# A change to a kernel

A Trainium2 kernel in raw Bass. Each change is traced through the code before it is run; then its result is given, and at the end why.

## The inputs

From the reference program:

~~~python
D_MODEL = 1024
BATCH = 1
SEQ = 1024
DEPTH = 1
CTX_LEN = 256
GRID_W = 64
MIX_WIDTH = D_MODEL
POOL_WIDTH = MIX_WIDTH // 2
POOL_GROUPS = 4
POOL_GROUP_W = POOL_WIDTH // POOL_GROUPS
POOL_WINDOWS = (2, 4, 8, 16)
GLA_WIDTH = MIX_WIDTH - POOL_WIDTH
GLA_HEADS = 4
GLA_DV = GLA_WIDTH // GLA_HEADS
GLA_DK = GLA_DV // 2
GLA_QK = GLA_HEADS * GLA_DK
GATE_RANK = 16
GATE_NORM = 16.0
CHUNK = 32
N_EXPERTS = 16
N_GROUPS = 4
EXPERTS_PER_GROUP = N_EXPERTS // N_GROUPS
TOP_K = 2
D_EXPERT = D_MODEL // 2
MOE_BLOCK = 128
N_MOD = 6
EPS = 1e-6
IN_SPLITS = (POOL_WIDTH, POOL_WIDTH + GLA_QK, POOL_WIDTH + 2 * GLA_QK,
             POOL_WIDTH + 2 * GLA_QK + GLA_WIDTH, POOL_WIDTH + 2 * GLA_QK + 2 * GLA_WIDTH)
IN_WIDTH = IN_SPLITS[-1] + 2 * GATE_RANK
kernel_name = "hybrid_pool_gla_moe_prefix_dit"
_drawn_inputs = setup_inputs
def setup_inputs(seed: int = 0) -> dict:
    key = jax.random.key(seed)
    ks = jax.random.split(key, 22)
    nrm = lambda kk, shape, scale: scale * jax.random.normal(kk, shape, jnp.float32)
    return {
        "x": nrm(ks[0], (BATCH, SEQ, D_MODEL), 1.0),
        "c": nrm(ks[1], (BATCH, D_MODEL), 1.0),
        "ctx": nrm(ks[2], (BATCH, CTX_LEN, D_MODEL), 1.0),
        "c_ctx": nrm(ks[3], (D_MODEL,), 1.0),
        "w_mod": nrm(ks[4], (DEPTH, D_MODEL, N_MOD * D_MODEL), 0.5 * D_MODEL ** -0.5),
        "b_mod": nrm(ks[5], (DEPTH, N_MOD * D_MODEL), 0.02),
        "norm1": 1.0 + nrm(ks[6], (DEPTH, D_MODEL), 0.05),
        "norm2": 1.0 + nrm(ks[7], (DEPTH, D_MODEL), 0.05),
        "w_in": nrm(ks[8], (DEPTH, D_MODEL, IN_WIDTH), D_MODEL ** -0.5),
        "w_gk2": nrm(ks[9], (DEPTH, 2, GATE_RANK, GLA_QK), GATE_RANK ** -0.5),
        "b_gk": nrm(ks[10], (DEPTH, 2, GLA_QK), 0.5),
        "w_pool": nrm(ks[11], (DEPTH, POOL_GROUPS, POOL_GROUP_W, POOL_GROUP_W), POOL_GROUP_W ** -0.5),
        "pool_scale": 1.0 + nrm(ks[12], (DEPTH, POOL_WIDTH), 0.1),
        "gla_gain": 1.0 + nrm(ks[13], (DEPTH, GLA_DV), 0.05),
        "w_out": nrm(ks[14], (DEPTH, MIX_WIDTH, D_MODEL), MIX_WIDTH ** -0.5),
        "w_router": nrm(ks[15], (D_MODEL, N_EXPERTS), D_MODEL ** -0.5),
        "router_bias": nrm(ks[16], (N_EXPERTS,), 0.01),
        "w1": nrm(ks[17], (DEPTH, N_EXPERTS, D_MODEL, D_EXPERT), D_MODEL ** -0.5),
        "w3": nrm(ks[18], (DEPTH, N_EXPERTS, D_MODEL, D_EXPERT), D_MODEL ** -0.5),
        "w2": nrm(ks[19], (DEPTH, N_EXPERTS, D_EXPERT, D_MODEL), D_EXPERT ** -0.5),
        "norm_f": 1.0 + nrm(ks[20], (D_MODEL,), 0.05),
    }
def setup_inputs(seed=0):
    import zlib
    import numpy as np
    out = dict(_drawn_inputs(seed))
    spreads = {}
    factors = {'ctx': 4.025, 'c_ctx': 4.714, 'gla_gain': 3.256}
    for name, (base, spread) in spreads.items():
        noise = np.random.default_rng([zlib.crc32(name.encode()), seed]).standard_normal(out[name].shape)
        drawn = base * np.exp(spread * noise) if base else spread * noise
        out[name] = __import__('jax').numpy.asarray(drawn.astype(out[name].dtype))
    for name, factor in factors.items():
        out[name] = (out[name] * factor).astype(out[name].dtype)
    return out
~~~

## The kernel

This version passes the check below. Parts that the changes do not touch are left out, as marked.

~~~python
from contextlib import ExitStack
import numpy as np
import concourse.bass as bass
from concourse import mybir
F32 = mybir.dt.float32
I32 = mybir.dt.int32
F32R = mybir.dt.float32r
ALU = mybir.AluOpType
ACT = mybir.ActivationFunctionType
AX = mybir.AxisListType
P = 128
D = 1024
KC = D // P
NX = 8
NCT = 2
NT = NX + NCT
N_MOD = 6
EPS = 1e-6
GRID_W = 64
GRID_H = NX * P // GRID_W
WINDOWS = (2, 4, 8, 16)
NG = len(WINDOWS)
HALF = 512
HEADS = 4
DV = 128
DK = 64
QK = HEADS * DK
RANK2 = 32
GATE_NORM = 16.0
COL_U, COL_Q, COL_V, COL_G, COL_R = 0, HALF, HALF + 2 * QK, 2 * HALF + 2 * QK, 3 * HALF + 2 * QK
MID = P // 2
NE = 16
NGR = 4
MAXB = 31
NB = MAXB + 1
UNIT = KC * HALF
BIG = 1.0e30
def box_inverse_counts():
    out = np.zeros((NG, GRID_H + GRID_W), np.float32)
    for g, w in enumerate(WINDOWS):
        for base, n in ((0, GRID_H), (GRID_H, GRID_W)):
            i = np.arange(n)
            count = np.clip(i + w - w // 2, 0, n) - np.clip(i - w // 2, 0, n)
            out[g, base:base + n] = (1.0 / count).astype(np.float32)
    return out.reshape(1, -1)
def hybrid_block(nc, x, c, ctx_in, c_ctx, w_mod, b_mod, norm1, norm2, w_in, w_gk2, b_gk, w_pool,
                 pool_scale, gla_gain, w_out, w_router, router_bias, w1, w3, w2, norm_f, inv_counts, out):
    with ExitStack() as stack:
        def sb(name, shape, dt=F32):
            return stack.enter_context(nc.sbuf_tensor(name, shape, dt))
        def sem(name):
            return stack.enter_context(nc.semaphore(name))
        ARENA = 49152
        with nc.sbuf_tensor("arena", [P, ARENA], F32) as arena:
            pass
        def at(off, pattern=None, n=None, **dims):
            v = arena[:, off:off + n]
            return v.rearrange(pattern, **dims) if pattern else v
        RING = 2
        LATE = RING
        O_HX = RING * UNIT
        O_S = O_HX + KC * NT * P
# ... lines 63 to 65 left out
        O_F = O_S + NX * HALF
        O_Q = O_F + 4096
        qdec = at(O_Q, "p (t d a i) -> p t d a i", NX * HALF, t=NX, d=2, a=2)
        O_K = O_Q + NX * HALF
        kdec = at(O_K, "p (t d a i) -> p t d a i", NT * HALF, t=NT, d=2, a=2)
        O_V = O_K + NT * HALF
        vals = at(O_V, "p (t n) -> p t n", NT * HALF, t=NT)
        O_G = O_V + NT * HALF
        gate = at(O_G, "p (t n) -> p t n", NX * HALF, t=NX)
        O_U = O_G + NX * HALF
        uT = at(O_U, "p (g t) -> p g t", NG * NX * P, g=NG)
        rows = at(O_K, "p (s n) -> p s n", NT * D, s=NT)
        absl = at(O_G, "p (s n) -> p s n", 1024, s=2)
        minl = at(O_G + 1024, "p (s n) -> p s n", 1024, s=2)
# ... lines 80 to 101 left out
        PLACES = 4
# ... lines 103 to 114 left out
        O_E = O_U
# ... lines 116 to 127 left out
        nfb = at(7 * D, None, D)
        ident = sb("ident", [P, P])
        mask = sb("mask", [P, 2, P])
        tri = sb("tri", [P, 2, P + 1])
# ... lines 132 to 137 left out
        silu_c = sb("silu_c", [P, KC, 2])
        mod = sb("mod", [P, 2, KC, 2])
        a1 = sb("a1", [P, KC, 2])
        stat = sb("stat", [P, 4 * NT + 8])
# ... lines 142 to 148 left out
        ost = sb("ost", [P, 12])
        wp = sb("wp", [P, NG, P])
        icnt = sb("icnt", [P, NG, GRID_H + GRID_W])
        w_rt = sb("w_rt", [P, KC, NE])
        bias_b = sb("bias_b", [P, NE])
        ps = stack.enter_context(nc.psum_tensor("ps", [P, 8, 512], F32))
        hx_dram = nc.dram_tensor("hx_rows", [NX * P, D], F32).ap()
        x_dram = nc.dram_tensor("x_rows", [NX * P, D], F32).ap()
        y_dram = nc.dram_tensor("y_rows", [NB * P, D], F32).ap()
        m_dram = nc.dram_tensor("mod_rows_dram", [8, HALF], F32).ap()
        names = """consts small_loaded small_turned small_ready silu_ready mod_used mod_row mod_turned mod_added mod_ready
            macc_ready mrow_done mrow_ready m_chain n2_loaded bmod_loaded mrow_stored bcast_loaded g2_loaded nf_loaded
            ss_ready pow_ready scaled turned hx_a hx_v
            rw_loaded gk_loaded r_done rT_ready lg_done lg_min lg_exp lg_ln sp_ready cum_done cum_read
            proj_done ev_a ev_v pool_w_loaded
            kt_done kt_ready kv_done state_step state_saved s_chain
            sc_done sc_masked s_summed o_done osq_ready oss_ready opow_ready on_ready og_ready ot_done mixg_ready
            box_chain pooled mixp_done mixp_ready
            y_done gated x2_ready ss2_ready pow2_ready hx2_ready hx2_turned hx2T_ready logit_done rl_ready rl_turned rl_out sig_ready
            r_chain route_ready rank_done slots_done table_ready
            tok_ready tok_seen high_seen high_seen_pool split_seen load_seen w3b_split gathered x_turned xh_ready xT_ready l1a l1b l1c silu_done hid_a hid_b hta htb
            hTh_a hTh_b hT_a hT_b
            l2_done y_filled x2_stored y_ready
            fin_add fss_ready fpow_ready fout_ready""".split()
        S = {n: sem(n) for n in names}
        row_loaded = [sem(f"row_loaded{t}") for t in range(NT)]
        ring_loaded = [sem(f"ring_loaded{i}") for i in range(RING + 1)]
        hx2_stored, y_stored, fin_loaded, x2_back, stored = (
            [sem(f"{n}{i}") for i in range(2)]
            for n in ("hx2_stored", "y_stored", "fin_loaded", "x2_back", "stored"))
        w_loaded, w_high, w_split = ([sem(f"{n}_{w}") for w in ("w1", "w3", "w2")] for n in ("w_loaded", "w_high", "w_split"))
        def link(eng, chain, ins):
            name, count = chain
            count[0] += 1
            ins.then_inc(S[name], 1)
            eng.wait_ge(S[name], count[0])
        wmod_v = w_mod[0].rearrange("(k p) n -> p k n", p=P)
        win_v = w_in[0].rearrange("(k p) n -> p k n", p=P)
        wout_v = w_out[0].rearrange("(k p) n -> p k n", p=P)
        units = ([(("mod", j), j % 2) for j in range(4)] + [(("v", 0), 0), (("u", 0), 1)] + [(("mod", j), LATE) for j in range(4, 9)]
                 + [(("qk", 0), 0)] + [(("mod", j), LATE) for j in range(9, 12)] + [(("g", 0), 1), (("out", 0), 0), (("out", 1), 1)])
        unit_slot = dict(units)
        unit_turn = {u: [v for v, at_slot in units if at_slot == slot].index(u) for u, slot in units}
        def unit_src(u):
            kind, j = u
            if kind == "mod":
                return wmod_v[:, :, j * HALF:(j + 1) * HALF]
            if kind == "out":
                return wout_v[:, :, j * HALF:(j + 1) * HALF]
            col = {"v": COL_V, "qk": COL_Q, "g": COL_G, "u": COL_U}[kind]
            return win_v[:, :, col:col + HALF]
        def unit_used(u):
            if u[0] == "mod" and u[1] < 4:
                return S["mod_used"], u[1] + 1
            if u[0] == "mod":
                return S["macc_ready"], u[1] - 3
            last = {"v": ("v", NT - 1), "qk": ("q", 1, 1), "g": ("g", NX - 1), "u": ("u", NG - 1, 1)}[u[0]]
            return S["proj_done"], group_no[last] + 1
        def unit_ready(eng, u):
            eng.wait_ge(ring_loaded[unit_slot[u]], 16 * (unit_turn[u] + 1))
            return ring[unit_slot[u]]
        tok_groups = [(0, 4), (4, 4), (8, 2)]
        groups = ([("v", t) for t in range(NT)] + [("u", p, g) for p in range(NG) for g in range(2)]
                  + [("k", a, g) for g in range(3) for a in range(2)] + [("q", a, g) for g in range(2) for a in range(2)]
                  + [("g", t) for t in range(NX)])
        PB = 4
        evac = {}
        na = nv = 0
        for n, g in enumerate(groups):
            on_act = g[0] == "g" or (g[0] == "v" and g[1] % 2 == 0) or (g[0] == "u")
            if on_act:
                na += 1
                evac[n] = ("ev_a", na)
            else:
                nv += 1
                evac[n] = ("ev_v", nv)
        group_no = {g: n for n, g in enumerate(groups)}
        def evacuated(g):
            s, v = evac[group_no[g]]
            return S[s], v
        def steps():
            fwd = [NX, NX + 1] + list(range(NX))
            bwd = [NX + 1, NX] + list(range(NX - 1, -1, -1))
            return list(zip(fwd, bwd))
        NTE = NX * NE
        rt = {}
        rt_at = O_U
        for n, shape in dict(s=[NX, NE], sbias=[NX, NE], hi=[32, 2], lo=[32, 2], t1=[32, 1], t2=[32, 1],
                             gm=[NX, 1], geq=[NX, NGR], goh=[NX, NGR], mb=[NX, NE], mx=[NX, 1], eq=[NX, NE],
                             oh1=[NX, NE], oh2=[NX, NE], sel=[4 + NX, NE], pre=[4 + NX, NE], pre2=[4 + NX, NE], tot=[1, NE],
                             nbl=[1, NE], cb=[1, NE + 8], cb2=[1, NE + 8], base=[1, NE], rank=[NX, NE],
                             s12=[2, NX], ssum=[NX, 1], wk=[2, NX], dest=[2, NX],
                             blkf=[2, NX], posf=[2, NX], prior=[NX, 2 * NGR]).items():
# ... lines 242 to 260 left out
        T_E, T_PLACE, T_NEW, T_NB = 0, NB, 4 * NB, 5 * NB
        block = stack.enter_context(nc.Block())
        @block.sync
        def _(sp):
            sp.dma_start(small_rows[0:8, :], c.rearrange("o (k p) -> (o k) p", p=P)).then_inc(S["small_loaded"], 16)
            sp.dma_start(small_rows[8:16, :], c_ctx.rearrange("(k p) -> k p", p=P)).then_inc(S["small_loaded"], 16)
            sp.dma_start(small_rows[16:24, :], norm1.rearrange("o (k p) -> (o k) p", p=P)).then_inc(S["small_loaded"], 16)
            sp.dma_start(small_rows[24:32, :], norm2.rearrange("o (k p) -> (o k) p", p=P)).then_inc(S["small_loaded"], 16)
            sp.dma_start(small_rows[32:80, :], b_mod.rearrange("o (k p) -> (o k) p", p=P)).then_inc(S["small_loaded"], 16)
            sp.dma_start(small_rows[80:84, :], pool_scale.rearrange("o (k p) -> (o k) p", p=P)).then_inc(S["small_loaded"], 16)
            sp.dma_start(small_rows[84:85, :], gla_gain).then_inc(S["small_loaded"], 16)
            for n, (u, slot) in enumerate(units):
                before = [v for v, at_slot in units[:n] if at_slot == slot]
                if before:
                    sp.wait_ge(*unit_used(before[-1]))
                sp.dma_start(ring[slot], unit_src(u)).then_inc(ring_loaded[slot], 16)
            def load_expert(e, turn, first=False):
                for j, w in enumerate((w1, w3, w2)):
                    n = 3 * turn + j
                    if first and n < 2:
                        sp.wait_ge(S["y_done"], 2 * (NX - 1) + j + 1)
                    elif first and n == 2:
                        sp.wait_ge(S["y_filled"], 16 * 2 * NX)
                        sp.wait_ge(S["x2_stored"], 16 * NX)
                        sp.wait_ge(S["hx2_ready"], NX)
                    elif not (first and n == 3):
                        if j == 2:
                            sp.wait_ge(w_split[1], e)
                            sp.sem_inc(S["split_seen"], 1)
                            sp.wait_ge(S["w3b_split"], e)
                        else:
                            sp.wait_ge(w_split[(j + 2) % 3], 2 * e - (2 if j == 0 else 0))
                        sp.sem_inc(S["split_seen"], 1)
                    if not (first and turn == 0):
                        sp.wait_ge(w_loaded[j], 16 * e)
                    k = KC if j < 2 else 4
                    sp.dma_start(raw[:, (n % PLACES) * UNIT:][:, 0:UNIT].rearrange("p (k n) -> p k n", k=k),
                                 w[0, bass.ds(e, 1)].rearrange("o (k p) n -> p (o k) n", p=P)).then_inc(w_loaded[j], 16)
            for e in range(PLACES):
                load_expert(e, e, first=True)
            with sp.Fori(1, NE // PLACES) as group:
                for turn in range(PLACES):
                    load_expert(group * PLACES + turn, turn)
            for done, count in ((w_split[0], 2 * NE), (w_split[1], NE), (S["w3b_split"], NE), (w_split[2], 2 * NE)):
                sp.wait_ge(done, count)
            for t in range(NX):
                sp.dma_start(x2[:, t, :], x_dram[t * P:(t + 1) * P, :]).then_inc(x2_back[t % 2], 16)
                if t % 2 == 1:
                    for par in range(2):
                        sp.wait_ge(x2_back[par], 16 * (t // 2 + 1))
            for t in range(NX):
                sp.wait_ge(S["fout_ready"], t + 1)
                sp.dma_start(out[0, t * P:(t + 1) * P, :], fin[:, t % 2, :]).then_inc(stored[t % 2], 16)
            for par in range(2):
                sp.wait_ge(stored[par], 16 * NX // 2)
        @block.gpsimd
        def _(pool):
            cc = ("consts", [0])
            link(pool, cc, pool.memset(ident[:, :], 0.0))
            link(pool, cc, pool.memset(mask[:, :, :], 1.0))
            link(pool, cc, pool.memset(tri[:, :, :], -1.0 / GATE_NORM))
            link(pool, cc, pool.memset(midc[:, :], 0.0))
            link(pool, cc, pool.memset(ones[:, :], 1.0))
            link(pool, cc, pool.memset(strict[:, :], 1.0))
            link(pool, cc, pool.memset(expo[:, :], -0.5))
            link(pool, cc, pool.memset(rT[32:33, :], 1.0))
            link(pool, cc, pool.memset(w_gk[0:32, :, :], 0.0))
            link(pool, cc, pool.iota(iota_p[:, :], pattern=[[1, P]], base=0, channel_multiplier=0,
                      allow_small_or_imprecise_dtypes=True))
            link(pool, cc, pool.iota(iota_e[:, :], pattern=[[-1, NE]], base=NE, channel_multiplier=0,
                      allow_small_or_imprecise_dtypes=True))
            link(pool, cc, pool.iota(tokid[:, :], pattern=[[P, NX]], base=0, channel_multiplier=1,
                      allow_small_or_imprecise_dtypes=True))
            link(pool, cc, pool.iota(thresh[:, :], pattern=[[P, KC]], base=0, channel_multiplier=0,
                      allow_small_or_imprecise_dtypes=True))
            link(pool, cc, pool.affine_select(out=ident[:, :], in_=ident[:, :], compare_op=ALU.not_equal, fill=1.0, base=0,
                               pattern=[[-1, P]], channel_multiplier=1))
            for m in (mask, tri[:, :, 0:P]):
                link(pool, cc, pool.affine_select(out=m[:, 0, :], in_=m[:, 0, :], compare_op=ALU.is_ge, fill=0.0, base=0,
                                   pattern=[[1, P]], channel_multiplier=-1))
                link(pool, cc, pool.affine_select(out=m[:, 1, :], in_=m[:, 1, :], compare_op=ALU.is_ge, fill=0.0, base=0,
                                   pattern=[[-1, P]], channel_multiplier=1))
            link(pool, cc, pool.affine_select(out=strict[:, :], in_=strict[:, :], compare_op=ALU.is_gt, fill=0.0, base=0,
                               pattern=[[1, P]], channel_multiplier=-1))
            link(pool, cc, pool.memset(midc[0:MID, 0:1], -1.0 / GATE_NORM))
            link(pool, cc, pool.memset(midc[MID:P, 1:2], -1.0 / GATE_NORM))
            for d in range(2):
                link(pool, cc, pool.tensor_scalar(tri[:, d, 0:P], tri[:, d, 0:P], midc[:, d:d + 1], None, ALU.subtract))
                link(pool, cc, pool.tensor_copy(tri[:, d, P:P + 1], midc[:, d:d + 1]))
            for d in range(2):
                pool.dma_start(w_gk[16 * d:16 * d + 16, d, :], w_gk2[0, d]).then_inc(S["gk_loaded"], 16)
            pool.dma_start(w_gk[32:33, :, :], b_gk).then_inc(S["gk_loaded"], 16)
            pool.dma_start(w_r[:, :, :], win_v[:, :, COL_R:COL_R + RANK2]).then_inc(S["rw_loaded"], 16)
            pool.dma_start(wp[:, :, :], w_pool[0].rearrange("g c n -> c g n")).then_inc(S["pool_w_loaded"], 16)
            pool.dma_start(icnt[:, :, :].rearrange("p g n -> p (g n)"),
                           inv_counts.partition_broadcast(P)).then_inc(S["pool_w_loaded"], 16)
            pool.dma_start(w_rt[:, :, :], w_router.rearrange("(k p) e -> p k e", p=P)).then_inc(S["pool_w_loaded"], 16)
            pool.dma_start(bias_b[:, :], router_bias.rearrange("(o e) -> o e", o=1).partition_broadcast(P))\
                .then_inc(S["pool_w_loaded"], 16)
            for t in range(NT):
                pool.wait_ge(S["ss_ready"], t + 1)
                pool.tensor_scalar(stat[:, NT + t:NT + t + 1], stat[:, t:t + 1], 1.0 / D, EPS, ALU.mult, ALU.add)\
                    .then_inc(S["box_chain"], 1)
                pool.wait_ge(S["box_chain"], t + 1)
                pool.tensor_tensor(stat[:, 2 * NT + t:2 * NT + t + 1], stat[:, NT + t:NT + t + 1], expo[:, 0:1], ALU.pow)\
                    .then_inc(S["pow_ready"], 1)
                pool.wait_ge(S["pow_ready"], t + 1)
            for i in range(8):
                pool.dma_start(bmod_row, b_mod[:, (4 + i) * HALF:(5 + i) * HALF]).then_inc(S["bmod_loaded"], 16)
                if i in (4, 5):
                    pool.dma_start(norm2_row, norm2[:, (i - 4) * HALF:(i - 3) * HALF]).then_inc(S["n2_loaded"], 16)
                pool.wait_ge(S["mrow_ready"], i + 1)
                pool.dma_start(m_dram[i:i + 1, :], mrow).then_inc(S["mrow_stored"], 16)
            bc = ("box_chain", [NT])
            for t in range(NX + 1):
                if t < NX:
# ... lines 377 to 402 left out
            def gather(b):
                pool.tensor_copy(block_tok[:, :], slot_tok[:, bass.ds(b, 1)]).then_inc(S["tok_ready"], 1)
                pool.wait_ge(S["tok_ready"], b + 1)
                pool.sem_inc(S["tok_seen"], 1)
                pool.indirect_dma_start(out=xg, out_offset=None, in_=hx_dram,
                                        in_offset=bass.IndirectOffsetOnAxis(ap=block_tok[:, :], axis=0))\
                    .then_inc(S["gathered"], 16)
# ... lines 410 to 422 left out
                            gather(b + 2)
                        with pool.If(new > 0):
                            half = slice(UNIT // 2, UNIT)
                            pool.wait_ge(w_high[1], 2 * e + 4)
                            pool.sem_inc(S["high_seen_pool"], 1)
                            pool.tensor_tensor(w3l[:, half], raw[:, bass.ds(place3 * UNIT + UNIT // 2, UNIT // 2)],
                                               w3h[:, half].bitcast(F32), ALU.subtract).then_inc(S["w3b_split"], 1)
                            pool.wait_ge(S["w3b_split"], e + 2)
                            for k in range(2):
                                part = slice(k * UNIT // 2, (k + 1) * UNIT // 2)
                                pool.wait_ge(w_high[2], 2 * e + (k + 3))
                                pool.sem_inc(S["high_seen_pool"], 1)
                                pool.tensor_tensor(w2l[:, part], raw[:, bass.ds(place2 * UNIT + k * (UNIT // 2), UNIT // 2)],
                                                   w2h[:, part].bitcast(F32), ALU.subtract).then_inc(w_split[2], 1)
                                pool.wait_ge(w_split[2], 2 * e + (k + 3))
            for par in range(2):
                pool.wait_ge(y_stored[par], 16 * NB // 2 + 16)
            for t in range(NX):
                if t >= 2:
                    pool.wait_ge(S["fin_add"], 2 * (t - 1))
                for k, buf in enumerate((y1, y2)):
                    pool.indirect_dma_start(out=buf[:, t % 2, :], out_offset=None, in_=y_dram,
                                            in_offset=bass.IndirectOffsetOnAxis(ap=desti[:, k, t:t + 1], axis=0))\
                        .then_inc(fin_loaded[t % 2], 16)
                if t >= 1:
                    pool.wait_ge(S["fss_ready"], t)
                    link(pool, bc, pool.tensor_scalar(stat[:, NT + t - 1:NT + t], stat[:, t - 1:t], 1.0 / D, EPS, ALU.mult, ALU.add))
                    pool.tensor_tensor(stat[:, 2 * NT + t - 1:2 * NT + t], stat[:, NT + t - 1:NT + t], expo[:, 0:1], ALU.pow)\
                        .then_inc(S["fpow_ready"], 1)
                    pool.wait_ge(S["fpow_ready"], t)
            t = NX
            pool.wait_ge(S["fss_ready"], t)
            link(pool, bc, pool.tensor_scalar(stat[:, NT + t - 1:NT + t], stat[:, t - 1:t], 1.0 / D, EPS, ALU.mult, ALU.add))
            pool.tensor_tensor(stat[:, 2 * NT + t - 1:2 * NT + t], stat[:, NT + t - 1:NT + t], expo[:, 0:1], ALU.pow)\
                .then_inc(S["fpow_ready"], 1)
        @block.scalar
        def _(act):
            def row_src(t):
                return x[0, t * P:(t + 1) * P, :] if t < NX else ctx_in[0, (t - NX) * P:(t - NX + 1) * P, :]
            for t in range(NT):
                act.dma_start(rows[:, t, :], row_src(t)).then_inc(row_loaded[t], 16)
            act.wait_ge(S["small_ready"], 1)
            act.activation(silu_c[:, :, :], small[:, 0:16].rearrange("p (w k) -> p k w", w=2), ACT.Silu)\
                .then_inc(S["silu_ready"], 1)
            for t in range(NT):
                act.wait_ge(row_loaded[t], 16)
                act.activation(sq0, rows[:, t, :], ACT.Square, accum_out=stat[:, t:t + 1])\
                    .then_inc(S["ss_ready"], 1)
                act.wait_ge(S["ss_ready"], t + 1)
            for j in range(4):
                act.wait_ge(S["mod_used"], j + 1)
                act.activation(mod_rows[:, j * HALF:(j + 1) * HALF], ps[0:2, 4 + j, :], ACT.Copy).then_inc(S["mod_row"], 1)
            act.wait_ge(S["mod_ready"], 2)
            for t in range(NT):
                which = 0 if t < NX else 1
                act.wait_ge(S["turned"], t + 1)
                for k in range(4, KC):
                    ins = act.activation(hxT[:, k, t * P:(t + 1) * P], ps[:, 2 * (t % 2) + 1, (k - 4) * P:(k - 3) * P],
                                         ACT.Identity, bias=mod[:, 0, k, which:which + 1], scale=a1[:, k, which:which + 1])
                ins.then_inc(S["hx_a"], 1)
            def ev(n):
                act.wait_ge(S["proj_done"], n + 1)
            def decays(t):
                act.wait_ge(S["lg_min"], 2 * (t + 1))
                act.activation(absl[:, t % 2, :], absl[:, t % 2, :], ACT.Exp, scale=-1.0).then_inc(S["lg_exp"], 1)
                act.wait_ge(S["lg_exp"], t + 1)
                act.activation(absl[:, t % 2, :], absl[:, t % 2, :], ACT.Ln, bias=1.0).then_inc(S["lg_ln"], 1)
            def decay_exp(t):
                act.wait_ge(S["cum_done"], t + 1)
                for d in range(2):
                    cum = ps[:, 5 + d, 0:2 * (P + 1)].rearrange("p (a i) -> p a i", a=2)
                    if t < NX:
                        act.activation(qdec[:, t, d], cum[:, :, 0:P], ACT.Exp)
                    act.activation(kdec[:, t, d], cum[:, :, 0:P], ACT.Exp, scale=-1.0)
                    end = P - 1 if d == 0 else 0
                    act.activation(dec2[:, t, d, :], cum[:, :, end], ACT.Exp)
                    ins = act.activation(dec1[:, t, d, :], cum[:, :, P], ACT.Exp)
                ins.then_inc(S["cum_read"], 1)
            decays(0)
            for t in range(NT):
                if t + 1 < NT:
                    decays(t + 1)
                if t % 2 == 0:
                    n = group_no[("v", t)]
# ... lines 507 to 529 left out
            for t in range(NX):
                act.dma_start(x2[:, t, :], row_src(t)).then_inc(row_loaded[t], 16)
            for first, dst in ((0, g1b), (4, a2b), (2, s2b)):
                act.dma_start(dst, m_dram[first:first + 2, :].rearrange("(o k) p -> o (k p)", o=1).partition_broadcast(P))\
                    .then_inc(S["bcast_loaded"], 16)
            def turned_out(u, h):
                act.wait_ge(S["hx2_turned"], 2 * u + h + 1)
                if h == 0 and u >= 1:
                    act.wait_ge(S["logit_done"], u)
                act.activation(hx2T[:, h * HALF:(h + 1) * HALF], ps[:, 7, :], ACT.Copy).then_inc(S["hx2T_ready"], 1)
            def mixed_pool(g):
                for h in range(2):
                    act.wait_ge(S["mixp_done"], 2 * g + h + 1)
                    act.activation(uT[:, g, h * HALF:(h + 1) * HALF], ps[:, 5 + h, :], ACT.Copy,
                                   scale=small[:, 80 + g:81 + g]).then_inc(S["mixp_ready"], 1)
# ... lines 545 to 581 left out
            act.dma_start(g2b, m_dram[6:8, :].rearrange("(o k) p -> o (k p)", o=1).partition_broadcast(P))\
                .then_inc(S["g2_loaded"], 16)
            def high(j, base, halves=(0, 1)):
                for k in halves:
                    part = slice(k * UNIT // 2, (k + 1) * UNIT // 2)
                    act.activation(w_hi[j][:, part], raw[:, bass.ds(base + k * (UNIT // 2), UNIT // 2)], ACT.Copy).then_inc(w_high[j], 1)
            for j in range(2):
                act.wait_ge(w_loaded[j], 16)
# ... lines 590 to 594 left out
            def turn_out(b):
                act.wait_ge(S["x_turned"], b + 1)
                act.activation(xTh[:, :], ps[:, 0:2, :].rearrange("p h n -> p (h n)"), ACT.Copy).then_inc(S["xh_ready"], 1)
# ... lines 598 to 641 left out
        def _(dve):
            dve.wait_ge(S["small_turned"], 1)
            dve.tensor_copy(small[:, :], ps[:, 7, 0:85]).then_inc(S["small_ready"], 1)
            for t in range(NT):
                dve.wait_ge(S["pow_ready"], t + 1)
                dve.tensor_scalar(rows[:, t, :], rows[:, t, :], stat[:, 2 * NT + t:2 * NT + t + 1], None, ALU.mult)\
                    .then_inc(S["scaled"], 1)
            dve.wait_ge(S["mod_turned"], 1)
            b_cols = small[:, 32:80].rearrange("p (s k) -> p s k", s=N_MOD)
            for w in range(2):
                dve.tensor_tensor(mod[:, 0:2, :, w], ps[:, 4, 0:32].rearrange("p (s k w) -> p s k w", s=2, w=2)[:, :, :, w],
                                  b_cols[:, 0:2, :], ALU.add).then_inc(S["mod_added"], 1)
            dve.wait_ge(S["mod_added"], 2)
            for w in range(2):
                dve.scalar_tensor_tensor(out=a1[:, :, w], in0=mod[:, 1, :, w], scalar=1.0, in1=small[:, 16:24],
                                         op0=ALU.add, op1=ALU.mult).then_inc(S["mod_ready"], 1)
            dve.wait_ge(S["mod_ready"], 2)
            for t in range(NT):
                which = 0 if t < NX else 1
                dve.wait_ge(S["turned"], t + 1)
                for k in range(4):
                    ins = dve.tensor_scalar(hxT[:, k, t * P:(t + 1) * P], ps[:, 2 * (t % 2), k * P:(k + 1) * P],
                                            a1[:, k, which:which + 1], mod[:, 0, k, which:which + 1], ALU.mult, ALU.add)
                ins.then_inc(S["hx_v"], 1)
            for g, (t0, n) in enumerate(tok_groups):
# ... lines 667 to 670 left out
            def late_sum(i):
                w = unit_ready(dve, ("mod", 4 + i))
                for k in range(KC):
                    if k == 0:
                        ins = dve.tensor_scalar(macc, w[:, k, :], silu_c[:, k, 0:1], None, ALU.mult)
                    else:
                        ins = dve.scalar_tensor_tensor(out=macc, in0=w[:, k, :], scalar=silu_c[:, k, 0:1],
                                                       in1=macc, op0=ALU.mult, op1=ALU.add)
                    if k < KC - 1:
                        link(dve, mc, ins)
                ins.then_inc(S["macc_ready"], 1)
            def late_row(i):
                dve.wait_ge(S["mrow_done"], i + 1)
                dve.wait_ge(S["bmod_loaded"], 16 * (i + 1))
                if i >= 1:
                    dve.wait_ge(S["mrow_stored"], 16 * i)
                ins = dve.tensor_tensor(mrow, ps[0:1, 7, :], bmod_row, ALU.add)
                if i in (4, 5):
                    link(dve, mc, ins)
                    dve.wait_ge(S["n2_loaded"], 16 * (i - 3))
                    ins = dve.scalar_tensor_tensor(out=mrow, in0=mrow, scalar=1.0,
                                                   in1=norm2_row, op0=ALU.add, op1=ALU.mult)
                ins.then_inc(S["mrow_ready"], 1)
            def min_and_abs(t):
                dve.wait_ge(S["lg_done"], t + 1)
                dve.tensor_scalar(minl[:, t % 2, :], ps[:, 4, :], 0.0, None, ALU.min).then_inc(S["lg_min"], 1)
                dve.wait_ge(S["lg_min"], 2 * t + 1)
                dve.scalar_tensor_tensor(out=absl[:, t % 2, :], in0=minl[:, t % 2, :], scalar=-2.0, in1=ps[:, 4, :],
                                         op0=ALU.mult, op1=ALU.add).then_inc(S["lg_min"], 1)
# ... lines 700 to 808 left out
            def residual(u, h):
                cols = slice(h * HALF, (h + 1) * HALF)
                dve.wait_ge(S["y_done"], 2 * u + h + 1)
                dve.tensor_tensor(hx2[:, u % 2, cols], ps[:, 5 + h, :], g1b[:, cols], ALU.mult).then_inc(S["gated"], 1)
                dve.wait_ge(S["gated"], 2 * u + h + 1)
                dve.tensor_tensor(x2[:, u, cols], x2[:, u, cols], hx2[:, u % 2, cols], ALU.add).then_inc(S["x2_ready"], 1)
            for t in range(NX + 1):
# ... lines 816 to 825 left out
                if t >= 1:
                    if u == 0:
                        dve.wait_ge(S["bcast_loaded"], 48)
                    dve.wait_ge(row_loaded[u], 32)
                    if u >= 2:
                        dve.wait_ge(hx2_stored[u % 2], 16 * (u // 2))
# ... lines 832 to 853 left out
            R = rt
# ... lines 855 to 861 left out
            G = R["sbias"].rearrange("p t (g j) -> p (t g) j", j=4)
# ... lines 863 to 870 left out
            def first_best(oh, values, eq, weights, shape):
                v(dve.tensor_reduce(R["mx"], values, AX.X, ALU.max))
                v(dve.tensor_tensor(eq, values, R["mx"].broadcast_to(shape), ALU.is_equal))
                v(dve.tensor_tensor(eq, eq, weights.unsqueeze(1).broadcast_to(shape), ALU.mult))
                v(dve.tensor_reduce(R["mx"], eq, AX.X, ALU.max))
                v(dve.tensor_tensor(oh, eq, R["mx"].broadcast_to(shape), ALU.is_equal))
# ... lines 877 to 905 left out
            for sh in (1, 2, 4, 8):
                v(dve.tensor_tensor(cb2[:, 8:], cb[:, 8:], cb[:, 8 - sh:8 + NE - sh], ALU.add))
                cb, cb2 = cb2, cb
            first = R["base"].rearrange("p o e -> p (o e)")
            v(dve.tensor_tensor(first, cb[:, 8:], nbl, ALU.subtract))
            def tables():
                v(dve.tensor_copy(tabs[:, T_NB:T_NB + 1], cb[:, 8 + NE - 1:8 + NE]))
                v(dve.tensor_tensor(cmpb, iota_p[:, 0:NB].unsqueeze(2).broadcast_to([P, NB, NE]),
                                    cb[:, 8:].unsqueeze(1).broadcast_to([P, NB, NE]), ALU.is_ge))
                v(dve.tensor_reduce(ebf[:, :], cmpb, AX.X, ALU.add))
                v(dve.tensor_scalar(ebf[:, :], ebf[:, :], float(NE - 1), None, ALU.min))
                v(dve.tensor_copy(tabs[:, T_E:T_E + NB], ebf[:, :]))
                for j in range(3):
                    v(dve.tensor_scalar(tabs[:, T_PLACE + j * NB:T_PLACE + (j + 1) * NB], ebf[:, :], 3.0, 3.0 + j, ALU.mult, ALU.add))
                place = tabs[:, T_PLACE:T_PLACE + 3 * NB]
                v(dve.tensor_scalar(place, place, PLACES - 1, None, ALU.bitwise_and))
                v(dve.tensor_tensor(tabs[:, T_NEW:T_NEW + NB - 1], ebf[:, 1:NB], ebf[:, 0:NB - 1], ALU.subtract))
            v(dve.scalar_tensor_tensor(out=R["rank"], in0=R["base"].broadcast_to([P, NX, NE]), scalar=float(P), in1=R["rank"],
                                       op0=ALU.mult, op1=ALU.add))
            for k, oh in enumerate(("oh1", "oh2")):
# ... lines 926 to 946 left out
            def turn_out(b):
                dve.wait_ge(S["xh_ready"], b + 1)
                dve.tensor_tensor(xTl[:, :], ps[:, 0:2, :].rearrange("p h n -> p (h n)"), xTh[:, :].bitcast(F32), ALU.subtract)\
                    .then_inc(S["xT_ready"], 1)
            def low(j, base, e, k):
                part = slice(k * UNIT // 2, (k + 1) * UNIT // 2)
                dve.wait_ge(w_high[j], 2 * e + (k + 1))
                dve.sem_inc(S["high_seen"], 1)
                dve.tensor_tensor(w_lo[j][:, part], raw[:, bass.ds(base + k * (UNIT // 2), UNIT // 2)],
                                  w_hi[j][:, part].bitcast(F32), ALU.subtract).then_inc(w_split[j], 1)
            turn_out(0)
# ... lines 958 to 969 left out
                        dve.tensor_tensor(hid[:, 0:256], hsil[:, 0:256], ps[:, 3, 0:256], ALU.mult).then_inc(S["hid_a"], 1)
                        dve.wait_ge(S["hTh_a"], b + 1)
                        dve.tensor_tensor(hTl[:, 0:256], ps[:, 5, 0:256], hTh[:, 0:256].bitcast(F32), ALU.subtract).then_inc(S["hT_a"], 1)
                        dve.wait_ge(S["l1c"], b + 1)
                        dve.tensor_tensor(hid[:, 256:512], hsil[:, 256:512], ps[:, 4, 0:256], ALU.mult).then_inc(S["hid_b"], 1)
                        with dve.If(new > 0):
                            low(0, place[0] * UNIT, e + 1, 0)
                        dve.wait_ge(S["hTh_b"], b + 1)
                        dve.tensor_tensor(hTl[:, 256:512], ps[:, 5, 256:512], hTh[:, 256:512].bitcast(F32), ALU.subtract).then_inc(S["hT_b"], 1)
                        turn_out(b + 1)
                        with dve.If(new > 0):
                            low(0, place[0] * UNIT, e + 1, 1)
                        dve.wait_ge(S["l2_done"], b + 1)
                        dve.wait_ge(y_stored[s], 16 * pair + 16)
                        for h in range(2):
                            cols = slice(h * HALF, (h + 1) * HALF)
                            dve.scalar_tensor_tensor(out=ysb[:, s, cols], in0=ps[:, 6 + h, :], scalar=slot_w[:, bass.ds(b, 1)],
                                                     in1=g2b[:, cols], op0=ALU.mult, op1=ALU.mult).then_inc(S["y_ready"], 1)
                        with dve.If(new > 0):
                            low(1, place[1] * UNIT, e + 1, 0)
            for t in range(NX + 1):
                if t < NX:
                    dve.wait_ge(fin_loaded[t % 2], 32 * (t // 2 + 1))
                    dve.wait_ge(x2_back[t % 2], 16 * (t // 2 + 1))
                    for k, buf in enumerate((y1, y2)):
                        dve.tensor_tensor(x2[:, t, :], x2[:, t, :], buf[:, t % 2, :], ALU.add).then_inc(S["fin_add"], 1)
                        dve.wait_ge(S["fin_add"], 2 * t + k + 1)
                if t >= 1:
                    u = t - 1
                    dve.wait_ge(S["fpow_ready"], u + 1)
                    if u == 0:
                        dve.wait_ge(S["nf_loaded"], 16)
                    if u >= 2:
                        dve.wait_ge(stored[u % 2], 16 * (u // 2))
                    dve.scalar_tensor_tensor(out=fin[:, u % 2, :], in0=x2[:, u, :], scalar=stat[:, 2 * NT + u:2 * NT + u + 1],
                                             in1=nfb, op0=ALU.mult, op1=ALU.mult).then_inc(S["fout_ready"], 1)
        @block.tensor
        def _(pe):
            pe.wait_ge(S["small_loaded"], 16 * 7)
            pe.wait_ge(S["consts"], 23)
            pe.transpose(ps[:, 7, 0:85], small_rows[:, :], ident[0:85, 0:85]).then_inc(S["small_turned"], 1)
            def turn_rows(t):
                pe.wait_ge(S["scaled"], t + 1)
                if t >= 2:
                    pe.wait_ge(S["hx_a"], t - 1)
                    pe.wait_ge(S["hx_v"], t - 1)
                for k in range(KC):
                    ins = pe.transpose(ps[:, 2 * (t % 2) + k // 4, (k % 4) * P:(k % 4 + 1) * P],
                                       rows[:, t, k * P:(k + 1) * P], ident[:, :])
                ins.then_inc(S["turned"], 1)
            def modulation(j):
                w = unit_ready(pe, ("mod", j))
                if j == 3:
                    pe.wait_ge(S["small_ready"], 1)
                for k in range(KC):
                    ins = pe.matmul(ps[0:2, 4 + j, :], silu_c[:, k, :], w[:, k, :], start=(k == 0), stop=(k == KC - 1))
                ins.then_inc(S["mod_used"], 1)
            def turn_mod(j):
                pe.wait_ge(S["mod_row"], j + 1)
                for m in range(4):
                    col = 8 * j + 2 * m
                    ins = pe.transpose(ps[:, 4, col:col + 2], mod_rows[:, j * HALF + m * P:j * HALF + (m + 1) * P], ident[0:2, 0:2])
                if j == 3:
                    ins.then_inc(S["mod_turned"], 1)
            turn_rows(0)
            turn_rows(1)
            pe.wait_ge(S["silu_ready"], 1)
            for j in range(4):
                modulation(j)
                if j >= 1:
                    turn_mod(j - 1)
            turn_mod(3)
            for t in range(2, NT):
                turn_rows(t)
            pe.wait_ge(S["rw_loaded"], 16)
            for g, (t0, n) in enumerate(tok_groups):
                pe.wait_ge(S["hx_a"], NT)
                pe.wait_ge(S["hx_v"], NT)
                for k in range(KC):
                    ins = pe.matmul(ps[0:32, g, 0:n * P], w_r[:, k, :], hxT[:, k, t0 * P:(t0 + n) * P],
                                    start=(k == 0), stop=(k == KC - 1))
                ins.then_inc(S["r_done"], 1)
            pe.wait_ge(S["rT_ready"], 3)
            pe.wait_ge(S["gk_loaded"], 48)
            def proj(n):
                g = groups[n]
                if n >= PB:
                    s, v = evac[n - PB]
                    pe.wait_ge(S[s], v)
                bank = n % PB
                if g[0] in "vg":
                    w = unit_ready(pe, (g[0], 0))
                    for k in range(KC):
                        ins = pe.matmul(ps[:, bank, :], hxT[:, k, g[1] * P:(g[1] + 1) * P], w[:, k, :],
                                        start=(k == 0), stop=(k == KC - 1))
                else:
                    kind, a, gr = g
                    w = unit_ready(pe, ("u" if kind == "u" else "qk", 0))
                    col = {"q": 0, "k": QK, "u": 0}[kind] + a * P
                    t0, m = tok_groups[gr]
                    for k in range(KC):
                        ins = pe.matmul(ps[:, bank, 0:m * P], w[:, k, col:col + P], hxT[:, k, t0 * P:(t0 + m) * P],
                                        start=(k == 0), stop=(k == KC - 1))
                ins.then_inc(S["proj_done"], 1)
            def logits(t):
                if t >= 1:
                    pe.wait_ge(S["lg_min"], 2 * t)
                pe.matmul(ps[:, 4, :], rT[:, t * P:(t + 1) * P], w_gk[:, :, :].rearrange("p d n -> p (d n)"),
                          start=True, stop=True).then_inc(S["lg_done"], 1)
            def cumulate(t):
                pe.wait_ge(S["sp_ready"], t + 1)
                if t >= 1:
                    pe.wait_ge(S["cum_read"], t)
                for d in range(2):
                    for a in range(2):
                        col = (2 * d + a) * P
                        ins = pe.matmul(ps[:, 5 + d, a * (P + 1):(a + 1) * (P + 1)], spl[:, t % 2, col:col + P], tri[:, d, :],
                                        start=True, stop=True)
                ins.then_inc(S["cum_done"], 1)
            def late_turn(i):
                pe.wait_ge(S["macc_ready"], i + 1)
                if i >= 1:
                    pe.wait_ge(S["mrow_ready"], i)
                pe.matmul(ps[0:1, 7, :], ones[:, 0:1], macc, start=True, stop=True).then_inc(S["mrow_done"], 1)
# ... lines 1094 to 1106 left out
            def turn_k(n):
                pe.wait_ge(S["ev_v"], nv)
                for d in range(2):
                    for a in range(2):
                        ins = pe.transpose(ps[:, 4, (2 * d + a) * P:(2 * d + a + 1) * P], kdec[:, steps()[n][d], d, a, :], ident[:, :])
                ins.then_inc(S["kt_done"], 1)
            turn_k(0)
# ... lines 1114 to 1133 left out
            def mix_pooled(g):
                pe.wait_ge(S["pooled"], g + 1)
                for h in range(2):
                    if g >= 1:
                        pe.wait_ge(S["mixp_ready"], 2 * (g - 1) + h + 1)
                    pe.matmul(ps[:, 5 + h, :], wp[:, g, :], uT[:, g, h * HALF:(h + 1) * HALF], start=True, stop=True)\
                        .then_inc(S["mixp_done"], 1)
            def scores(t):
                if t >= 1:
                    pe.wait_ge(S["sc_masked"], 2 * t)
                for h in range(2):
                    r = slice(DK * h, DK * h + DK)
                    for d in range(2):
                        for a in range(2):
                            ins = pe.matmul(ps[:, h, (2 * d + a) * P:(2 * d + a + 1) * P], kdec[r, t, d, a, :], qdec[r, t, d, a, :],
                                            start=True, stop=True)
                ins.then_inc(S["sc_done"], 1)
# ... lines 1151 to 1163 left out
            def turn_outputs(t):
                pe.wait_ge(S["og_ready"], t + 1)
                if t >= 1:
                    pe.wait_ge(S["mixg_ready"], t)
                for h in range(HEADS):
                    ins = pe.transpose(ps[:, 4, h * P:(h + 1) * P], onorm[:, h * DV:(h + 1) * DV], ident[:, :])
                ins.then_inc(S["ot_done"], 1)
            def project_out(t, h):
                w = unit_ready(pe, ("out", h))
                if h == 0:
                    pe.wait_ge(S["mixg_ready"], t + 1)
                    if t == 0:
                        pe.wait_ge(S["mixp_ready"], 2 * NG)
                if t >= 1:
                    pe.wait_ge(S["gated"], 2 * (t - 1) + h + 1)
                for k in range(KC):
                    m = uT[:, k, t * P:(t + 1) * P] if k < NG else gate[:, t, (k - NG) * P:(k - NG + 1) * P]
                    ins = pe.matmul(ps[:, 5 + h, :], m, w[:, k, :], start=(k == 0), stop=(k == KC - 1))
                ins.then_inc(S["y_done"], 1)
            def turn_normed(u, h):
                if h == 0:
                    pe.wait_ge(S["hx2_ready"], u + 1)
                    if u >= 1:
                        pe.wait_ge(S["rl_out"], u)
                else:
                    pe.wait_ge(S["hx2T_ready"], 2 * u + 1)
                for k in range(4):
                    ins = pe.transpose(ps[:, 7, k * P:(k + 1) * P], hx2[:, u % 2, (4 * h + k) * P:(4 * h + k + 1) * P], ident[:, :])
                ins.then_inc(S["hx2_turned"], 1)
            def router(u):
                pe.wait_ge(S["hx2T_ready"], 2 * u + 2)
                for k in range(KC):
                    ins = pe.matmul(ps[0:NE, 7, 0:P], w_rt[:, k, :], hx2T[:, k * P:(k + 1) * P],
                                    start=(k == 0), stop=(k == KC - 1))
                ins.then_inc(S["logit_done"], 1)
            def turn_logits(u):
                pe.wait_ge(S["rl_ready"], u + 1)
                pe.transpose(ps[:, 7, P:P + NE], rlT[:, :], ident[0:NE, 0:NE]).then_inc(S["rl_turned"], 1)
            for t in range(NX + 2):
                if t < NX:
# ... lines 1204 to 1239 left out
            def turn_block(b):
                pe.wait_ge(S["gathered"], 16 * b + 16)
                for k in range(KC):
                    ins = pe.transpose(ps[:, k // 4, (k % 4) * P:(k % 4 + 1) * P], xg[:, k * P:(k + 1) * P], ident[:, :])
                ins.then_inc(S["x_turned"], 1)
            def product(out_ap, parts, lhs, w_parts, cols, start, stop):
                for n, (l, w) in enumerate(((0, 0), (0, 1), (1, 0))):
                    ins = pe.matmul(out_ap, parts[l][:, lhs], w_parts[w][:, cols], start=start and n == 0, stop=stop and n == 2)
                return ins
            turn_block(0)
            with pe.Fori(0, NB // 2) as pair:
                i = pair * 2
                for s in range(2):
                    with pe.If(i + s < nb):
# ... lines 1254 to 1263 left out
                        for q, done in enumerate(("l1b", "l1c")):
                            for k in range(KC):
# ... lines 1266 to 1270 left out
                                if q == 1 and k == 3:
                                    pe.wait_ge(S["hid_a"], b + 1)
                                    for m in range(2):
                                        h_ins = pe.transpose(ps[:, 5, m * P:(m + 1) * P], hid[:, m * P:(m + 1) * P], ident[:, :])
                                    h_ins.then_inc(S["hta"], 1)
                            ins.then_inc(S[done], 1)
# ... lines 1277 to 1279 left out
                        for k in range(4):
# ... lines 1281 to 1288 left out
                            if k == 0:
                                pe.wait_ge(S["hid_b"], b + 1)
                                for m in range(2):
                                    h_ins = pe.transpose(ps[:, 5, (2 + m) * P:(3 + m) * P], hid[:, (2 + m) * P:(3 + m) * P], ident[:, :])
                                h_ins.then_inc(S["htb"], 1)
                        ins.then_inc(S["l2_done"], 1)
_INS = ["x", "c", "ctx", "c_ctx", "w_mod", "b_mod", "norm1", "norm2", "w_in", "w_gk2", "b_gk", "w_pool",
        "pool_scale", "gla_gain", "w_out", "w_router", "router_bias", "w1", "w3", "w2", "norm_f"]
_OUT = (1, NX * P, D)
def kernel(**inputs):
# ... lines 1299 to 1305 left out
    for name, a in values:
        arrays[f"in_{name}_dram"] = a
        args.append(nc.dram_tensor(f"in_{name}_dram", a.shape, _mybir.dt.from_np(a.dtype), kind="ExternalInput").ap())
    args.append(nc.dram_tensor("out_dram", _OUT, F32, kind="ExternalOutput").ap())
# ... lines 1310 to 1313 left out
~~~

## The check

Each version is built for the chip and then run in the instruction-level simulator with its race detector on. The run must end, and the outputs must be finite and agree with the reference within bounds. A version can fail by a data race, a semaphore race, a deadlock, NaN or inf, wrong values, a read of memory that it has not written, or a refusal by the build. The simulator fills memory that was never written with NaN and refuses most reads of bytes that still belong to an earlier tile.

## Change 1, to the kernel above

~~~diff
--- before.py
+++ after.py
@@ -185,8 +185,9 @@
         wmod_v = w_mod[0].rearrange("(k p) n -> p k n", p=P)
         win_v = w_in[0].rearrange("(k p) n -> p k n", p=P)
         wout_v = w_out[0].rearrange("(k p) n -> p k n", p=P)
-        units = ([(("mod", j), j % 2) for j in range(4)] + [(("v", 0), 0), (("u", 0), 1)] + [(("mod", j), LATE) for j in range(4, 9)]
-                 + [(("qk", 0), 0)] + [(("mod", j), LATE) for j in range(9, 12)] + [(("g", 0), 1), (("out", 0), 0), (("out", 1), 1)])
+        units = ([(("mod", 0), 0), (("mod", 1), 1), (("mod", 2), LATE), (("mod", 3), 0), (("v", 0), 1), (("u", 0), 0)]
+                 + [(("mod", j), LATE) for j in range(4, 9)] + [(("qk", 0), 1)] + [(("mod", j), LATE) for j in range(9, 12)]
+                 + [(("g", 0), 0), (("out", 1), 1), (("out", 0), 0)])
         unit_slot = dict(units)
         unit_turn = {u: [v for v, at_slot in units if at_slot == slot].index(u) for u, slot in units}
         def unit_src(u):
@@ -317,6 +318,8 @@
         def _(pool):
             cc = ("consts", [0])
             link(pool, cc, pool.memset(ident[:, :], 0.0))
+            link(pool, cc, pool.affine_select(out=ident[:, :], in_=ident[:, :], compare_op=ALU.not_equal, fill=1.0, base=0,
+                               pattern=[[-1, P]], channel_multiplier=1))
             link(pool, cc, pool.memset(mask[:, :, :], 1.0))
             link(pool, cc, pool.memset(tri[:, :, :], -1.0 / GATE_NORM))
             link(pool, cc, pool.memset(midc[:, :], 0.0))
@@ -333,8 +336,6 @@
                       allow_small_or_imprecise_dtypes=True))
             link(pool, cc, pool.iota(thresh[:, :], pattern=[[P, KC]], base=0, channel_multiplier=0,
                       allow_small_or_imprecise_dtypes=True))
-            link(pool, cc, pool.affine_select(out=ident[:, :], in_=ident[:, :], compare_op=ALU.not_equal, fill=1.0, base=0,
-                               pattern=[[-1, P]], channel_multiplier=1))
             for m in (mask, tri[:, :, 0:P]):
                 link(pool, cc, pool.affine_select(out=m[:, 0, :], in_=m[:, 0, :], compare_op=ALU.is_ge, fill=0.0, base=0,
                                    pattern=[[1, P]], channel_multiplier=-1))
@@ -459,11 +460,12 @@
         def _(act):
             def row_src(t):
                 return x[0, t * P:(t + 1) * P, :] if t < NX else ctx_in[0, (t - NX) * P:(t - NX + 1) * P, :]
-            for t in range(NT):
-                act.dma_start(rows[:, t, :], row_src(t)).then_inc(row_loaded[t], 16)
             act.wait_ge(S["small_ready"], 1)
             act.activation(silu_c[:, :, :], small[:, 0:16].rearrange("p (w k) -> p k w", w=2), ACT.Silu)\
                 .then_inc(S["silu_ready"], 1)
+            act.wait_ge(ring_loaded[0], 16)
+            for t in range(NT):
+                act.dma_start(rows[:, t, :], row_src(t)).then_inc(row_loaded[t], 16)
             for t in range(NT):
                 act.wait_ge(row_loaded[t], 16)
                 act.activation(sq0, rows[:, t, :], ACT.Square, accum_out=stat[:, t:t + 1])\
@@ -1006,7 +1008,7 @@
         @block.tensor
         def _(pe):
             pe.wait_ge(S["small_loaded"], 16 * 7)
-            pe.wait_ge(S["consts"], 23)
+            pe.wait_ge(S["consts"], 2)
             pe.transpose(ps[:, 7, 0:85], small_rows[:, :], ident[0:85, 0:85]).then_inc(S["small_turned"], 1)
             def turn_rows(t):
                 pe.wait_ge(S["scaled"], t + 1)
@@ -1031,14 +1033,13 @@
                     ins = pe.transpose(ps[:, 4, col:col + 2], mod_rows[:, j * HALF + m * P:j * HALF + (m + 1) * P], ident[0:2, 0:2])
                 if j == 3:
                     ins.then_inc(S["mod_turned"], 1)
-            turn_rows(0)
-            turn_rows(1)
             pe.wait_ge(S["silu_ready"], 1)
             for j in range(4):
                 modulation(j)
-                if j >= 1:
-                    turn_mod(j - 1)
-            turn_mod(3)
+            turn_rows(0)
+            turn_rows(1)
+            for j in range(4):
+                turn_mod(j)
             for t in range(2, NT):
                 turn_rows(t)
             pe.wait_ge(S["rw_loaded"], 16)
@@ -1051,6 +1052,7 @@
                 ins.then_inc(S["r_done"], 1)
             pe.wait_ge(S["rT_ready"], 3)
             pe.wait_ge(S["gk_loaded"], 48)
+            pe.wait_ge(S["consts"], 25)
             def proj(n):
                 g = groups[n]
                 if n >= PB:
~~~

### Trace

1. The hunks in order.
- `units` is reordered. Slot 0 holds mod0, mod3, u, g, out0; slot 1 holds mod1, v, qk, out1; slot LATE holds mod2, mod4 to mod11. This touches `ring_loaded`, `mod_used`, `macc_ready` and `proj_done`.
- The `affine_select` on `ident` moves to second place in the `consts` chain, and its old copy is removed.
- ACT issues the ten row loads after the Silu and after `act.wait_ge(ring_loaded[0], 16)`.
- PE's first wait falls from `consts` 23 to 2.
- PE runs `modulation(0..3)` (banks 4 to 7), then `turn_rows(0)` and `turn_rows(1)` (banks 0 to 3), then `turn_mod(0..3)` (bank 4).
- PE gains `pe.wait_ge(S["consts"], 25)` before the projections.

2. The ring's waits on SP come from `unit_used(before[-1])`.
- mod0, mod1 and mod2 have no predecessor and go at once.
- mod3 (slot 0) waits for `mod_used` 1, v (slot 1) for 2, u (slot 0, after mod3) for 4, and mod4 (LATE, after mod2) for 3.
- mod5 waits for `macc_ready` 1, and so on to mod8 at 4. qk waits for `proj_done` 10, since v is groups 0 to 9. mod9 waits for `macc_ready` 5 and mod11 for 7.
- g waits for 18 (u is groups 10 to 17), out1 for 28 (k ends at 24, q at 28), out0 for 36.

Each wait covers the last reader of the overwritten slot. For the mod0 to mod3 units and the projections the increment sits on the last matmul, and the Trainium skill's TensorE page states that matmuls complete in program order.

3. Do the consumers still ask for the right count? `unit_ready` computes `16 * (unit_turn[u] + 1)` from the same list:
- slot 0: mod0 16, mod3 32, u 48, g 64, out0 80;
- slot 1: mod1 16, v 32, qk 48, out1 64;
- LATE: mod2 16, mod4 32, mod11 144.

No count is left from the old order in the printed lines.

4. The expert loads start with `sp.wait_ge(S["y_done"], 2 * (NX - 1) + j + 1)`, which is 15 for j=0 and 16 for j=1. These match `project_out(7, 0)`, which reads out0, and `project_out(7, 1)`, which reads out1. out0 stays in slot 0 and out1 in slot 1, so the pairing survives whichever was loaded first.

5. LATE is now written at the start. Can that hit a live buffer? The definition of `ring` is left out. Before the change, mod4 was the first LATE load, and it followed u's wait for `mod_used` 4. That point did not order the squares of t=2..9 through `sq0`, the `mod_rows` copy of j=3, or the late row transposes, so in passing code those buffers cannot lie in LATE. Buffers that live through mod11 cannot either. A buffer finished before that old point, such as `small_rows`, is not excluded this way. Its placement is left out, and no printed line shows an overlap.

6. Does `consts` 2 cover `ident`? `link` increments and then makes Pool wait: 1 is the memset, 2 the `affine_select`. The wait between them also orders the Pool instructions. The first transpose reads only `ident[0:85, 0:85]` and `small_rows`. The later transposes also read `ident`, which nobody rewrites.

7. What did 23 cover besides `ident`? The masks, `tri`, `ones`, `rT` row 32 and the `w_gk` memset, among others. The total is 9 memsets, 4 iotas, 1 select, 4 selects, 1 for `strict`, 2 for `midc` and 4 in the last loop: 25. So the new wait can be met.

PE reads `rT` and `w_gk` in `logits`, `tri` in `cumulate` and `ones` in `late_turn`, all defined after it. The earlier r products read `w_r` and `hxT`, guarded by `rw_loaded`, `hx_a` and `hx_v`. For DVE and ACT, Pool reaches the `pow_ready` loop only after all 25 waits, and `scaled` follows `pow_ready`. Before it come only `small` and the Silu, which use none of the constants.

8. Is there a cycle at the start? SP loads the small rows, then mod0, mod1 and mod2. PE needs `small_loaded` 112 and `consts` 2, and turns. DVE raises `small_ready`. ACT does the Silu, waits for `ring_loaded[0]` 16, which needs no ACT work, and issues the rows. PE does modulation 0, which lets mod3 load; modulations 1 and 2 follow; modulation 3 needs 32 on slot 0. Only then does `turn_rows(0)` wait for `scaled` 1, which needs row load, square, power and DVE. None of these waits for PE's row turns.

9. Could `turn_mod(0)` block? ACT reaches the `mod_row` copies after ten squares. These need only `row_loaded` and their own `ss_ready`, and `mod_used` is already 4. After `turn_mod(3)`, DVE passes `mod_turned` and raises `mod_ready`, and both engines read turned rows 0 and 1. `turn_rows(2)` waits for `hx_a` 1 and `hx_v` 1, which can come. At t=9 it waits for 8 of each, the earlier reader of banks 2 and 3.

10. PSUM banks. The modulations write banks 4 to 7. Bank 7 held the turned small rows, and `modulation(3)` keeps `pe.wait_ge(S["small_ready"], 1)`. `turn_mod(0)` overwrites bank 4 after `mod_row` 1, when ACT has finished reading that bank. While turns 1 to 3 write bank 4, ACT reads only banks 5 to 7. DVE reads bank 4 after `mod_turned`. Rows 0 and 1 use banks 0 to 3, with no earlier user. No pair of engines meets in a bank.

11. Is ACT's new wait on `ring_loaded[0]` ambiguous? mod3 increments the same semaphore, possibly before ACT reaches its wait. But mod3 is issued after `mod_used` 1, which follows PE's own wait for 16, so mod0's full 16 have arrived. The two DMAs are never in flight together, and the mixed-count hazard on the DMA page does not arise. The wait only delays the rows, and `rows[:, t, :]` is read after `row_loaded[t]`.

12. Values: `turn_mod` fills the same columns `8 * j + 2 * m` from the same `mod_rows`. The sums and their order are unchanged, and no operand gets a new shape or engine.

13. Weighing: no printed line leads to a fault. The riskiest new access is mod2's early load into LATE. Reuse by mod4 is closed by `mod_used` 3, and most aliases are excluded by step 5; the left-out placement of `small_rows` is the remaining doubt. The forecast is that the version passes.

Verdict before the run: it passes the check (chance of passing: 88 in 100).

### Result

The version passed the check.

## Why change 1 passed

A near version deadlocked:

~~~text
DeadlockException: Deadlock detected!
simulate(): machine quiescent with 59 timeline(s) still parked — deadlock:
  core 0 I-1010: parked on SemWait { wait: SyncWait { sync_type: semaphore, id: 131, ant_name: Some("lg_min"), wait_mode: sem_ge_imm, wait_value: Some(2), wait_reg: None }, receive_overhead_ns: 8 }
  core 0 I-1913: parked on SemWait { wait: SyncWait { sync_type: semaphore, id: 130, ant_name: Some("lg_done"), wait_mode: sem_ge_imm, wait_value: Some(1), wait_reg: None }, receive_overhead_ns: 7 }
[cut]
~~~

From that version to this one:

~~~diff
--- before.py
+++ after.py
@@ -1053,5 +1053,5 @@
             pe.wait_ge(S["rT_ready"], 3)
             pe.wait_ge(S["gk_loaded"], 48)
-            pe.wait_ge(S["consts"], 27)
+            pe.wait_ge(S["consts"], 25)
             def proj(n):
                 g = groups[n]
~~~

Dropping PE's first wait from `consts` 23 to 2 takes the direct early wait from later readers of `ones`, `w_gk`, `rT` row 32 and `tri[:, 0]`; 23 never covered links 24 and 25, which finish `tri[:, 1]`. These readers stay ordered through `scaled`, which follows `pow_ready` and so all 25 of Pool's links. The added `pe.wait_ge(S["consts"], 25)`, ahead of the projections, makes the guard direct again and covers all of `tri`. All the links come before Pool's first DMA: 9 memsets, 4 iotas, 1 select on `ident`, 4 on `mask` and `tri`, 1 on `strict`, 2 memsets of `midc` and 4 in the last loop, 25 in all. The wait can be met, and it stands before `logits`, `cumulate` and `late_turn`.

The near version differs only in asking for 27, two more than Pool ever gives. PE parks there, since the printed links end at 25 and this value is the only line that differs from the version that passed; the message as cut does not show PE's wait. It shows what follows: the wait on `lg_done` 1 is that of `min_and_abs(0)`, fed by PE's `logits`, and the wait on `lg_min` 2 is that of `decays(0)`, fed by `min_and_abs(0)`. With no logits, neither is met.

The deciding rule comes from the code: a `wait_ge` value must not exceed the increments that can arrive before it.

On a chip. No chip run of this version is shown, and a pass in the simulator leaves that open.

The trace in hindsight. The forecast was right. Step 7 decided it: its sum of 25 recounts correctly and sets the wait at exactly the reachable total.

Step 5 is false where it says the old point "did not order the squares of t=2..9 through `sq0`". In the old order `turn_mod(0)` waited for `mod_row` 1 before modulations 2 and 3, and ACT makes `mod_row` 1 only after all ten squares, so `mod_used` 4 did order them. That argument therefore does not keep `sq0` out of LATE. Step 5 also rested on left-out placements of `ring`, `sq0` and `small_rows`; the pass shows no clash there in the simulator.

Step 7 is false in two places. It counts `tri` among what 23 covered, though links 24 and 25 still write `tri[:, 1]`. It also says that only `small` and the Silu come before `scaled`, though ACT's squares do too and its `mod_rows` copies can; none of these reads a Pool constant, so its conclusion stands.

The counts in steps 2, 3, 4 and 9 recount correctly.

To carry over. When an early semaphore wait is lowered and a later one added to cover the rest, count every increment the producer makes before that point: the new value must cover all that later readers need and that no other chain of waits already orders, and must not exceed the total.
